# A change to a kernel

A Trainium2 kernel in Tile. Each change is traced through the code before it is run; then its result is given, and at the end why.

## The inputs

From the reference program:

~~~python
D_MODEL = 1024
BATCH = 1
SEQ = 256
DEPTH = 2
CTX_LEN = 256
GRID_W = 64
HEAD_DIM = 64
ROPE_BASE = 10000.0
N_MOD = 9
FFN_DIM = 2816
A_HEADS = 4
A_VDIM = 2 * HEAD_DIM
B_HEADS = 4
B_KDIM = 64
B_VDIM = 128
GATE_RANK = 16
GATE_TAU = 16.0
GLA_CHUNK = 64
C_HEADS = 8
C_KV_HEADS = 2
WINDOW = 128
Q_BLOCK = 128
KEY_SPAN = Q_BLOCK + 2 * WINDOW
NEG_INF = -1e30
MIX_SIZES = (A_HEADS * 2 * HEAD_DIM, A_HEADS * 2 * HEAD_DIM, A_HEADS * A_VDIM,
             B_HEADS * B_KDIM, B_HEADS * B_KDIM, B_HEADS * B_VDIM, 2 * GATE_RANK, B_HEADS * B_VDIM,
             C_HEADS * HEAD_DIM, C_KV_HEADS * HEAD_DIM, C_KV_HEADS * HEAD_DIM, 3 * D_MODEL)
IN_COLS = sum(MIX_SIZES)
SPLITS = tuple(int(s) for s in np.cumsum(MIX_SIZES)[:-1])
kernel_name = 'hybrid_prefix_dit_block'
_first_inputs = setup_inputs
_narrow_inputs = setup_inputs
~~~

The reference program's inputs, by name, type and shape:

~~~text
x: float32 [1, 256, 1024]
c: float32 [1, 1024]
ctx: float32 [1, 256, 1024]
c_ctx: float32 [1024]
w_ada: float32 [2, 1024, 9216]
b_ada: float32 [2, 9216]
norm_g: float32 [2, 3, 1024]
w_ffn1_in: float32 [2, 1024, 5632]
w_ffn1_out: float32 [2, 2816, 1024]
w_ffn2_in: float32 [2, 1024, 5632]
w_ffn2_out: float32 [2, 2816, 1024]
w_mix_in: float32 [2, 1024, 6944]
diff_lambda: float32 [2, 4, 64]
diff_subln: float32 [2, 128]
gla_gate_w: float32 [2, 2, 16, 256]
gla_gate_b: float32 [2, 2, 256]
gla_norm: float32 [2, 128]
swa_sink: float32 [2, 8]
w_br_a: float32 [2, 512, 1024]
w_br_b: float32 [2, 512, 1024]
w_br_c: float32 [2, 512, 1024]
w_mix_out: float32 [2, 1024, 1024]
final_g: float32 [1024]
~~~

## The kernel

This version passes the check below. Parts that the changes do not touch are left out, as marked.

~~~python
import math
from collections import deque
from contextlib import ExitStack
import concourse.bass as bass
import concourse.tile as tile
from concourse import mybir
from concourse._compat import with_exitstack
F32 = mybir.dt.float32
F32R = mybir.dt.float32r
U32 = mybir.dt.uint32
ACTF = mybir.ActivationFunctionType
ALU = mybir.AluOpType
AX = mybir.AxisListType
D = 1024
KD = 8
T = 256
FFN = 2816
KF = FFN // 128
DEPTH = 2
EPS = 1e-6
AQ, AK, AV = 0, 512, 1024
BQ, BK, BV, GLOW, RR = 1536, 1792, 2048, 2560, 2592
CQ, CK = 3104, 3616
GATES = 3872
C_COS, C_SIN, C_TRI, C_WIN, C_ID = 0, 256, 512, 1024, 1280
C_COLS = 1408
N_STAGE, N_SPLIT = 6, 4
N_SLOT = 69
# ... lines 29 to 34 left out
class Ring:
    def __init__(self, pool, n, prefix):
        self.pool, self.prefix, self.count = pool, prefix, 0
        self.free = deque(f"{prefix}{i}" for i in range(n))
        self.n = n
        self.low = n
        self.held = {}
    def get(self, dtype=F32, shape=(128, 512)):
        assert self.free, f"{self.prefix}: none left"
        tag = self.free.popleft()
        self.low = min(self.low, len(self.free))
        self.count += 1
        t = self.pool.tile(list(shape), dtype, name=f"{self.prefix}_t{self.count}", tag=tag, bufs=1)
        self.held[id(t)] = (t, tag)
        return t
    def put(self, *tiles):
        for t in tiles:
            self.free.append(self.held.pop(id(t))[1])
class Unit:
    def __init__(self, src, shape, parts, split=True):
        self.src, self.shape, self.parts, self.split = src, shape, parts, split
        self.raw = self.hi = self.lo = None
        self.turned = 0
        self.far = False
class Halves:
    def __init__(self, views):
        self.views = views
    def __getitem__(self, at):
        p, k, c = at
        return self.views[k // 2][p, k % 2, c]
def f32(ap):
    return ap.bitcast(F32)
@with_exitstack
def trunk_kernel(ctx: ExitStack, tc: tile.TileContext, a: dict, out: bass.AP, dbg=None):
    nc = tc.nc
    const = ctx.enter_context(tc.tile_pool(name="const", bufs=1))
    wp = ctx.enter_context(tc.tile_pool(name="w", bufs=1))
    sp = ctx.enter_context(tc.tile_pool(name="s", bufs=1))
    small = ctx.enter_context(tc.tile_pool(name="small", bufs=4))
    pp = ctx.enter_context(tc.tile_pool(name="pp", bufs=1, space=bass.MemoryType.PSUM))
    dram = ctx.enter_context(tc.tile_pool(name="dram", bufs=1, space=bass.MemoryType.DRAM))
    ctx.enter_context(tc.manual_schedule())
    S = Ring(sp, N_SLOT, "s")
    P = Ring(pp, 8, "p")
    def mm(o, l, r, start=True, stop=True):
        nc.tensor.matmul(o, l, r, start=start, stop=stop)
    def mm3(o, lh, ll, rh, rl, start, stop):
        mm(o, lh, rh, start, False)
        mm(o, lh, rl, False, False)
        mm(o, ll, rh, False, stop)
    def act(o, i, f, **kw):
        nc.scalar.activation(out=o, in_=i, func=f, **kw)
    def tt(o, x, y, op):
        nc.vector.tensor_tensor(out=o, in0=x, in1=y, op=op)
    def stt(o, x, s, y, op0, op1):
        nc.vector.scalar_tensor_tensor(out=o, in0=x, scalar=s, in1=y, op0=op0, op1=op1)
    def split(src, hi, lo):
        act(hi, src, ACTF.Copy)
        tt(lo, src, f32(hi), ALU.subtract)
    def col(v, name):
        t = const.tile([128, 1], F32, name=name)
        nc.vector.memset(t, v)
        return t
    kf = const.tile([128, C_COLS], F32, name="kf")
# ... lines 99 to 105 left out
    ones_d = const.tile([128, 128], F32, name="ones_d")
    nc.vector.memset(ones_d, 1.0 / D)
    sc = const.tile([128, KD, 32], F32, name="sc")
    nc.vector.memset(sc, 0.0)
    pick = const.tile([128, 2, 32], F32, name="pick")
# ... lines 111 to 113 left out
    cols = [const.tile([128, 108], F32, name=f"cols{l}") for l in range(DEPTH)]
    mods = [const.tile([128, 9, KD, 2], F32, name=f"mods{l}") for l in range(DEPTH)]
    sink = const.tile([128, DEPTH, 8], F32, name="sink")
    lamb = const.tile([128, DEPTH], F32, name="lamb")
    NG, BADA, SUB, GN, FG = 0, 24, 96, 97, 98
    xt = [None] * KD
    hh = [None] * KD
    hl = [None] * KD
    raw = {}
    n_part = 0
    def first_loads():
        cr = raw["c"] = S.get()
        nc.sync.dma_start(out=cr[0:8, 0:128], in_=a["c"].rearrange("o (k p) -> (o k) p", p=128))
        nc.scalar.dma_start(out=cr[8:16, 0:128], in_=a["c_ctx"].rearrange("(k p) -> k p", p=128))
        nc.scalar.dma_start(out=kf[:, C_ID:C_ID + 128], in_=a["k_f"][:, C_ID:C_ID + 128])
        for l in range(DEPTH):
            r = raw["rows", l] = S.get()
            nc.gpsimd.dma_start(out=r[24:96, 0:128], in_=a["b_ada"][l].rearrange("(k p) -> k p", p=128))
            nc.gpsimd.dma_start(out=r[0:24, 0:128], in_=a["norm_g"][l].rearrange("n (k p) -> (n k) p", p=128))
            nc.gpsimd.dma_start(out=r[96:97, 0:128], in_=a["diff_subln"][l:l + 1, :])
            nc.gpsimd.dma_start(out=r[97:98, 0:128], in_=a["gla_norm"][l:l + 1, :])
            nc.gpsimd.dma_start(out=r[98:106, 0:128], in_=a["final_g"].rearrange("(k p) -> k p", p=128))
    def token_loads():
        for half in range(2):
            for t in range(4):
                r = raw["t", half, t] = S.get()
                src = a["x"] if t < 2 else a["ctx"]
                nc.sync.dma_start(out=r, in_=src[0, (t % 2) * 128:(t % 2 + 1) * 128, half * 512:(half + 1) * 512])
    def opening():
        cr = raw.pop("c")
        ps = P.get()
        nc.tensor.transpose(ps[:, 0:16], cr[0:16, 0:128], ident[0:16, 0:16])
        act(sc[:, :, 0:1], ps[:, 0:8].rearrange("p (k o) -> p k o", o=1), ACTF.Silu)
        act(sc[:, :, 1:2], ps[:, 8:16].rearrange("p (k o) -> p k o", o=1), ACTF.Silu)
        P.put(ps)
        S.put(cr)
        exp_ln_tables()
    def params(l):
        r = raw.pop(("rows", l))
        ps = P.get()
        nc.tensor.transpose(ps[:, 0:106], r[0:106, 0:128], ident[0:106, 0:106])
        nc.vector.tensor_copy(out=cols[l][:, 0:106], in_=ps[:, 0:106])
        P.put(ps)
        S.put(r)
    def tokens(k):
        half, j = divmod(k, 4)
        ps = P.get()
        for t in range(4):
            nc.tensor.transpose(ps[:, t * 128:(t + 1) * 128], raw["t", half, t][:, j * 128:(j + 1) * 128], ident)
        xt[k] = S.get()
        if k % 2:
            nc.vector.tensor_copy(out=xt[k], in_=ps)
        else:
            act(xt[k], ps, ACTF.Copy)
        square(k, slice(0, 2 * T), ps)
        P.put(ps)
        if j == 3:
            S.put(*[raw.pop(("t", half, t)) for t in range(4)])
    def side_loads():
        nc.sync.dma_start(out=kf[:, 0:C_ID], in_=a["k_f"][:, 0:C_ID])
        for l in range(DEPTH):
            nc.sync.dma_start(out=sink[:, l, :], in_=a["swa_sink"][l:l + 1, :].to_broadcast([128, 8]))
            lp = S.get()
            nc.sync.dma_start(
                out=lp[:, 0:256],
                in_=a["diff_lambda"][l].rearrange("(o i) d -> o (i d)", o=1).to_broadcast([128, 256]),
            )
            v = lp[:, 0:256].rearrange("p (i m d) -> p i m d", i=2, m=2)
            pr = lp[:, 256:384].rearrange("p (i d) -> p i d", i=2)
            tt(pr, v[:, :, 0, :], v[:, :, 1, :], ALU.mult)
            s = small.tile([128, 2], F32, name="lam_s")
            nc.vector.tensor_reduce(out=s, in_=pr, axis=AX.X, op=ALU.add)
            e = small.tile([128, 2], F32, name="lam_e")
            act(e, s, ACTF.Exp)
            lam_init = 0.8 - 0.6 * math.exp(-0.3 * l)
            stt(lamb[:, l:l + 1], e[:, 1:2], lam_init, e[:, 0:1], ALU.subtract, ALU.subtract)
            S.put(lp)
    ada_ps = {}
    def ada_product(l, i, k, w, b0=0, nb=KD):
        if k == 0:
            ada_ps[l, i] = P.get()
        ps = ada_ps[l, i]
# ... lines 196 to 202 left out
        if k == KD - 1:
            ada_done(l, i, ada_ps.pop((l, i)), b0, nb)
    def ada_done(l, i, ps, b0=0, nb=KD, streams_=2):
        tr = S.get()
        nc.vector.transpose(out=tr[:, 0:32 * nb], in_=ps[:, 0:32 * nb])
        P.put(ps)
        m = mods[l][:, i, b0:b0 + nb, 0:streams_]
        def wide(c0):
            c = cols[l][:, c0 + b0:c0 + b0 + nb]
            return c.rearrange("p (b o) -> p b o", o=1).to_broadcast([128, nb, streams_])
        tt(m, tr[:, 0:32 * nb].rearrange("p (b r) -> p b r", r=32)[:, :, 0:streams_], wide(BADA + 8 * i), ALU.add)
        S.put(tr)
        if i % 3 == 1:
            stt(m, m, 1.0, wide(NG + 8 * (i // 3)), ALU.add, ALU.mult)
        elif i in (2, 8):
            nc.vector.tensor_scalar_mul(out=m, in0=m, scalar1=0.5)
    ada_acc = {}
    def ada_step(l, i, k, w):
        ns = 1 if l == DEPTH - 1 and i >= 5 else 2
        if k == 0:
            ada_acc[l, i] = [[S.get(), S.get()] for _ in range(ns)]
        acc = ada_acc[l, i]
        for s in range(ns):
            eng = nc.vector
            for hf in range(2):
                o, x, c = acc[s][hf], w[:, 512 * hf:512 * hf + 512], sc[:, k, s:s + 1]
                if k == 0:
                    eng.tensor_scalar_mul(out=o, in0=x, scalar1=c)
                else:
                    eng.scalar_tensor_tensor(out=o, in0=x, scalar=c, in1=o, op0=ALU.mult, op1=ALU.add)
        if k == KD - 1:
            later(lambda: ada_sum(l, i, ns), 4)
    def ada_sum(l, i, ns):
        acc = ada_acc.pop((l, i))
        ps = P.get()
        for hf in range(2):
            for s in range(ns):
                v = acc[s][hf].rearrange("p (b g c) -> p b g c", g=4, c=32)
                for g in range(4):
                    mm(ps[32 * g:32 * g + 32, 128 * hf:128 * hf + 128].rearrange("p (b c) -> p b c", c=32),
                       pick[:, s, :], v[:, :, g, :], s == 0, s == ns - 1)
        for a_ in acc:
            S.put(*a_)
        ada_done(l, i, ps, streams_=ns)
    def ada_units(l, i):
        def part(k):
            return lambda u: ada_step(l, i, k, u.raw)
        return [
            Unit(a["w_ada"][l, 128 * k:128 * k + 128, D * i:D * i + D], (1, D), [part(k)], split=False)
            for k in range(KD)
        ]
    def first_ada(b0):
        w = {}
        def load_(i, k):
            w[i, k] = S.get()
            c0 = D * i + 128 * b0
            nc.sync.dma_start(out=w[i, k], in_=a["w_ada"][0, 128 * k:128 * k + 128, c0:c0 + 512])
        def product(i, k):
            ada_product(0, i, k, w[i, k], b0, 4)
            S.put(w.pop((i, k)))
        ik = [(i, k) for i in (1, 0) for k in range(KD)]
        return [lambda x=x: load_(*x) for x in ik], [lambda x=x: product(*x) for x in ik]
    def exp_ln_tables():
        nc.scalar.preload_act_table_set("natural_log_exp_and_others")
    def streams(n):
        return [(s, slice(T * s, T * s + T)) for s in range(n // T)]
    st = {}
    put_off = deque()
    def later(f, parts=1):
        put_off.append((n_part + parts, f))
    def square(m, c, x=None):
        x = x or xt[m]
        if m == 0:
            if c.start == 0:
                st["sq"] = S.get()
            act(st["sq"][:, c], x[:, c], ACTF.Square)
        else:
            sq = S.get()
            act(sq[:, c], x[:, c], ACTF.Square)
            tt(st["sq"][:, c], st["sq"][:, c], sq[:, c], ALU.add)
            S.put(sq)
    def rstd_of(ps, c, o, scale=1.0):
        act(o[:, c], ps[:, c], ACTF.Ln, bias=eps, scale=scale)
        act(o[:, c], o[:, c], ACTF.Exp, scale=-0.5)
    def scale_of(c):
        if c.start == 0:
            st["r"] = S.get()
        ps = P.get()
        mm(ps[:, c], ones_d, st["sq"][:, c])
        rstd_of(ps, c, st["r"])
        P.put(ps)
    def modulate(l, ni, ss, ks, beside=False):
        todo = []
        for k, s in ((k, s) for k in ks for s in ss):
            c = slice(T * s, T * s + T)
            if s == 0 and beside:
                hh[k] = S.get(F32R)
                hl[k] = hh[k][:, T:2 * T]
            elif s == 0:
                hh[k], hl[k] = S.get(F32R), S.get(F32R)
            t, shift = S.get(), mods[l][:, 3 * ni, k, s:s + 1]
            stt(t[:, c], xt[k][:, c], mods[l][:, 3 * ni + 1, k, s:s + 1], st["r"][:, c], ALU.mult, ALU.mult)
            act(hh[k][:, c], t[:, c], ACTF.Identity, bias=shift)
            todo.append((k, c, t, shift))
        for k, c, t, shift in todo:
            stt(hl[k][:, c], t[:, c], shift, f32(hh[k][:, c]), ALU.add, ALU.subtract)
            S.put(t)
    def norm_over():
        S.put(st["r"], st["sq"])
    def norm(l, ni, s, n):
        scale_of(slice(T * s, T * s + T))
        modulate(l, ni, (s,), range(KD), n == T)
        if T * s + T == n:
            norm_over()
    def drop_h(beside=False):
        for k in range(KD):
            S.put(hh[k])
            if not beside:
                S.put(hl[k])
    def wblock(w, r0, nk, c0, nc_):
        return w[r0:r0 + 128 * nk, c0:c0 + nc_].rearrange("(k p) c -> p k c", p=128)
    def residual(l, i, m, c, ps, wide=False):
        for s in range(c.start // T, c.stop // T):
            cs = slice(T * s, T * s + T)
            stt(xt[m][:, cs], ps[:, cs], mods[l][:, i, m, s:s + 1], xt[m][:, cs], ALU.mult, ALU.add)
            if wide:
                stt(xt[m][:, cs], ps[:, T:2 * T], mods[l][:, i, m, s:s + 1], xt[m][:, cs], ALU.mult, ALU.add)
    def fm_units(w, c0, width, n, done, rh=None, kd=KD, r0=0, by_stream=False, turned=0, wide=False):
        rh = rh or (lambda k: (hh[k], hl[k]))
        box = {}
        units = []
        nm = (width + 127) // 128
        cols_ = [slice(0, T), slice(T, n)] if by_stream and n > T else [slice(0, n)]
        for k0 in range(0, kd, 4):
            nk = min(4, kd - k0)
            def part(m, c, k0=k0, nk=nk):
                def go(u):
                    if k0 == 0 and c.start == 0:
                        box[m] = P.get()
                    ps = box[m]
                    cs = slice(128 * m, min(128 * m + 128, width))
                    o = ps[0:cs.stop - cs.start, c]
                    if wide:
                        for k in range(nk):
                            h = rh(k0 + k)[0]
                            mm(ps, u.hi[:, k, cs], h, k0 + k == 0, False)
                            mm(ps[:, 0:T], u.lo[:, k, cs], h[:, 0:T], False, k0 + k == kd - 1)
                    for k in range(0 if wide else nk):
                        h = rh(k0 + k)[0]
                        mm(o, u.hi[:, k, cs], h[:, c], k0 + k == 0, False)
                        mm(o, u.lo[:, k, cs], h[:, c], False, False)
                    for k in range(0 if wide else nk):
                        mm(o, u.hi[:, k, cs], rh(k0 + k)[1][:, c], False, k0 + k == kd - 1)
                    def out_():
                        if by_stream == "twice":
                            done(m, ps, c)
                        elif c.stop == n:
                            done(m, ps, slice(0, n))
                        if c.stop == n:
                            P.put(ps)
                    return k0 + nk == kd and out_
                return go
            u = Unit(wblock(w, r0 + 128 * k0, nk, c0, width), (nk, width), [part(m, c) for c in cols_ for m in range(nm)])
            u.cost = nk * nm * n
            u.turned = turned
            units.append(u)
        return units
    def across(before, between, norm_of, after, n):
        seq = []
        if n == T:
            for u in after:
                u.far = True
            u = after[0]
            seq += before + [("prep", u)] + between + [("split", u), lambda: norm_of(0), ("split", after[1])]
            return seq + [("part", u, p) for p in u.parts] + after[1:]
        def parts(us, s, then=None, at=1):
            for i, u in enumerate(us):
                if s == 0:
                    seq.append(("prep", u))
                h = len(u.parts) // 2
                seq.extend(("part", u, p) for p in u.parts[h * s:h * s + h])
                if then and i + 1 == at:
                    seq.append(then)
            return not us and then and seq.append(then)
        for u in after:
            u.far = True
        seq.extend(("split", u) for u in after[:2])
        parts(before, 0)
        parts(before, 1, lambda: norm_of(0), 1)
        seq.extend(("split", u) for u in after[2:])
        seq.extend(between)
        parts(after, 0, lambda: norm_of(1), 2)
        parts(after, 1)
        return seq
    def ffn(l, w_in, w_out, n, gi, after, by_stream=True):
        first, units, last = [], [], []
        wide = n == T
        bounds = [0, KF] if wide else [0, 12, KF]
        for p0, p1 in zip(bounds, bounds[1:]):
            gs = {}
            for b in range(p0, p1, 2):
                sil = {}
                def up(m, ps, c, sil=sil):
                    sil[m] = S.get()
                    if wide:
                        act(sil[m][:, c], ps[:, c], ACTF.Copy)
                        tt(sil[m][:, c], sil[m][:, c], ps[:, T:2 * T], ALU.add)
                        act(sil[m][:, c], sil[m][:, c], ACTF.Silu)
                    else:
                        act(sil[m][:, c], ps[:, c], ACTF.Silu)
                def gate(m, ps, c, b=b, sil=sil, gs=gs):
                    s = sil.pop(m)
                    if wide:
                        act(s[:, T:2 * T], ps[:, c], ACTF.Copy)
                        tt(s[:, T:2 * T], s[:, T:2 * T], ps[:, T:2 * T], ALU.add)
                        tt(s[:, c], s[:, c], s[:, T:2 * T], ALU.mult)
                        g = S.get(F32R)
                        gs[b + m] = (g, g[:, T:2 * T])
                    else:
                        tt(s[:, c], s[:, c], ps[:, c], ALU.mult)
                        gs[b + m] = (S.get(F32R), S.get(F32R))
                    split(s[:, c], gs[b + m][0][:, c], gs[b + m][1][:, c])
                    S.put(s)
                us = fm_units(w_in[l], 128 * b, 256, n, up, by_stream=by_stream and b == 0, wide=wide)
                us += fm_units(w_in[l], FFN + 128 * b, 256, n, gate, by_stream=by_stream and b == 0, wide=wide)
                if b == 0:
                    first = us
                else:
                    units += us
            if p1 == KF:
                units += [lambda: drop_h(wide), exp_ln_tables]
            for cb in range(0, KD, 2):
                end = p1 == KF and cb == KD - 2
                def down(m, ps, c, cb=cb, done=p1 == KF):
                    residual(l, gi, cb + m, c, ps, wide)
                    if done:
                        after(cb + m, c)
                us = fm_units(
                    w_out[l], 128 * cb, 256, n, down, rh=lambda k, gs=gs, p0=p0: gs[p0 + k], kd=p1 - p0, r0=128 * p0,
                    by_stream=end and "twice", wide=wide,
                )
                if end:
                    last = us
                else:
                    units += us
            def free(gs=gs):
                for t in gs.values():
                    S.put(*t[0:1 if wide else 2])
            if p1 < KF:
                units.append(free)
        return first, units, last, free
    def mixer(l, n):
        w = a["w_mix_in"][l]
        lam_init = 0.8 - 0.6 * math.exp(-0.3 * l)
        subg = small.tile([128, 1], F32, name="subg")
        lags_a, lags_c, weights = ((LAGS_A0, LAGS_C0, WEIGHTS0), (LAGS_A1, LAGS_C1, WEIGHTS1))[l]
        aq, ak, av = {}, {}, {}
        bq, bk, bv, bkt = {}, {}, {}, {}
        cq, ck, cv, rr = {}, {}, {}, {}
        glow = {}
        la, kd = {}, {}
        oh = {}
        def rope(ps, nq):
            q, r = S.get(), S.get()
            for g in range(0, 128, 32):
                tt(r[g:g + 32, 0:T], ps[g ^ 32:(g ^ 32) + 32, 0:T], sin[g ^ 32:(g ^ 32) + 32], ALU.mult)
            tt(q[:, 0:T], ps[:, 0:T], cos, ALU.mult)
            if nq > T:
                act(q[:, T:nq], ps[:, T:nq], ACTF.Copy)
            nc.gpsimd.tensor_tensor(out=q[:, 0:T], in0=q[:, 0:T], in1=r[:, 0:T], op=ALU.subtract)
            S.put(r)
            return q
        def keep(dst, b, nq, made):
            def done(m, ps, c):
                q = rope(ps, nq)
                later(lambda: dst.update({b + m: made(q)}), 2 + m)
            return done
        def tm_units(c0, dst):
            box = {}
            units = []
            for k0 in range(0, KD, 2):
                def part(t, k0=k0):
                    def go(u):
                        if k0 == 0:
                            box[t] = P.get()
                        ps = box[t]
                        ts = slice(128 * t, 128 * t + 128)
                        for k in range(2):
                            mm3(ps, hh[k0 + k][:, ts], hl[k0 + k][:, ts], u.hi[:, k, :], u.lo[:, k, :],
                                k0 + k == 0, k0 + k == KD - 1)
                        def out_():
                            dst[t] = S.get()
                            act(dst[t], ps, ACTF.Copy)
                            P.put(ps)
                        return k0 + 2 == KD and out_
                    return go
                units.append(Unit(wblock(w, 128 * k0, 2, c0, 512), (2, 512), [part(t) for t in range(4)]))
                units[-1].cost = 8 * 512
            return units
        def twice(dst, b, nq):
            def done(m, ps, c):
                for i in range(2):
                    h = 2 * (b + m) + i
                    dst[h] = S.get()
                    act(dst[h][0:64, 0:nq], ps[64 * i:64 * i + 64, 0:nq], ACTF.Copy)
                    nc.gpsimd.tensor_copy(out=dst[h][64:128, 0:nq], in_=dst[h][0:64, 0:nq])
            return done
        def bk_done(m, ps, c):
            twice(bk, 0, 2 * T)(m, ps, c)
        def bk_tokens():
            for i in range(2):
                pt = P.get()
                for j in range(2):
                    for h in range(4):
                        nc.tensor.transpose(
                            pt[:, 256 * j + 64 * h:256 * j + 64 * h + 64],
                            bk[h][0:64, 128 * (2 * i + j):128 * (2 * i + j) + 128], ident[0:64, 0:64],
                        )
                bkt[i] = S.get()
                act(bkt[i], pt, ACTF.Copy)
                P.put(pt)
        def ckv_done(m, ps, c):
            if m == 0:
                q = rope(ps, 2 * T)
                def keys():
                    for kv in range(2):
                        home = slice(64 * kv, 64 * kv + 64)
                        kh, kl = ck[kv] = S.get(F32R), S.get(F32R)
                        for i in range(2):
                            act(kh[64 * i:64 * i + 64, :], q[home, :], ACTF.Copy)
                        for i in range(2):
                            nc.gpsimd.tensor_tensor(
                                out=kl[64 * i:64 * i + 64, :], in0=q[home, :], in1=f32(kh[home, :]), op=ALU.subtract)
                    S.put(q)
# ... lines 537 to 540 left out
                def values():
                    pt = P.get()
                    for t in range(4):
                        nc.tensor.transpose(pt[:, 128 * t:128 * t + 128], v[:, 128 * t:128 * t + 128], ident)
                    S.put(v)
                    cv[0] = S.get()
                    act(cv[0], pt, ACTF.Copy)
                    P.put(pt)
                later(values)
        def gate_weights():
            g = glow["w"] = S.get()
            nc.gpsimd.memset(g[0:33, :], 0.0)
            v = g.rearrange("p (h d e) -> p h d e", h=4, d=2)
            for d in range(2):
                nc.gpsimd.dma_start(
                    out=v[16 * d:16 * d + 16, :, d, :], in_=a["gla_gate_w"][l, d].rearrange("r (h e) -> r h e", e=64))
                nc.gpsimd.dma_start(
                    out=v[32:33, :, d, :], in_=a["gla_gate_b"][l, d:d + 1].rearrange("o (h e) -> o h e", e=64))
        def glow_done(m, ps, c):
            glow[0] = S.get()
            act(glow[0][0:32, :], ps[0:32, :], ACTF.Copy)
            nc.vector.memset(glow[0][32:33, :], 1.0)
        def r_done(b):
            def done(m, ps, c):
                t = S.get()
                sigmoid(t, ps, n)
                rr[b + m] = S.get()
                tt(rr[b + m][:, 0:n], t[:, 0:n], ps[:, 0:n], ALU.mult)
                S.put(t)
            return done
        def sigmoid(o, ps, n):
            act(o[:, 0:n], ps[:, 0:n], ACTF.Exp, scale=-1.0)
            act(o[:, 0:n], o[:, 0:n], ACTF.Ln, bias=one)
            act(o[:, 0:n], o[:, 0:n], ACTF.Exp, scale=-1.0)
        def keys_of(s):
            return (0, 512) if s == 0 else (T, T)
        def transposed(p, nk):
            pt = P.get()
            for t in range(nk // 128):
                nc.tensor.transpose(pt[:, 128 * t:128 * t + 128], p[:, 128 * t:128 * t + 128], ident)
            S.put(p)
            o = S.get()
            act(o[:, 0:nk], pt[:, 0:nk], ACTF.Copy)
            P.put(pt)
            return o
        def head_norm(po, n, gcol, o, mul=None):
            sq = S.get()
            act(sq[:, 0:n], po[:, 0:n], ACTF.Square)
            return sq
        def halves(q):
            qs = [S.get(F32R) for _ in range(2)]
            for m in range(2):
                r, o = slice(64 * m, 64 * m + 64), slice(64 - 64 * m, 128 - 64 * m)
                act(qs[m][r, 0:n], q[r, 0:n], ACTF.Copy)
                nc.gpsimd.tensor_tensor(out=qs[m][o, 0:n], in0=q[r, 0:n], in1=f32(qs[m][r, 0:n]), op=ALU.subtract)
            S.put(q)
            return qs
        def doubled(k):
            kh, kl = [S.get(F32R) for _ in range(2)], [S.get(F32R) for _ in range(2)]
            for m in range(2):
                r, o = slice(64 * m, 64 * m + 64), slice(64 - 64 * m, 128 - 64 * m)
                act(kh[m][r, :], k[r, :], ACTF.Copy)
                nc.vector.tensor_copy(out=kh[m][o, :], in_=k[r, :])
                nc.vector.memset(f32(kl[m][o, :]), 0.0)
                nc.gpsimd.tensor_tensor(out=kl[m][r, :], in0=k[r, :], in1=f32(kh[m][r, :]), op=ALU.subtract)
            S.put(k)
            return kh, kl
        def score(o, q, c, kh, kl):
            mm(o, q[:, c], kh, True, False)
            mm(o, q[:, c], kl, False, True)
        def a_items():
            o_ps = {}
            def item(h, s, qb, first, last):
# ... lines 614 to 616 left out
                def s0():
# ... lines 618 to 623 left out
                    v = small.tile([128, 8], F32, name="av_s")
# ... lines 625 to 639 left out
                def s1():
                    box["t"] = transposed(box["p"], nk)
                def s2():
                    if first:
                        o_ps[h] = P.get()
                    for t in range(nk // 128):
                        mm(o_ps[h][:, c], av[k0 // 128 + t][:, 128 * h:128 * h + 128],
                           box["t"][:, 128 * t:128 * t + 128], t == 0, t == nk // 128 - 1)
                    S.put(box["t"])
                    if last:
                        box["sq"] = head_norm(o_ps[h], n, None, None)
                def s3():
                    if last:
                        finish_head(o_ps[h], box["sq"], subg, None, "a", h)
# ... lines 654 to 677 left out
        def c_items():
            o_ps = {}
            def item(hp, s, qb, first, last):
# ... lines 681 to 684 left out
                def s0():
# ... lines 686 to 691 left out
                    v = small.tile([128, 12], F32, name="cv_s")
# ... lines 693 to 712 left out
                def s1():
                    box["t"] = [transposed(p, nk) for p in box["p"]]
# ... lines 715 to 740 left out
                def s0():
                    ps = P.get()
                    mm(ps, glow[0][0:33, ts], glow["w"][0:33, :])
                    e = S.get()
                    act(e, ps, ACTF.Abs)
                    act(e, e, ACTF.Exp, scale=-1.0)
                    act(e, e, ACTF.Ln, bias=one)
                    la[t] = S.get()
                    stt(la[t], ps, 0.0, e, ALU.min, ALU.subtract)
                    P.put(ps)
                    S.put(e)
# ... lines 752 to 811 left out
                    def state(d, ch):
                        return sts[ch // 4][64 * d:64 * d + 64, 128 * (ch % 4):128 * (ch % 4) + 128]
# ... lines 814 to 843 left out
                def s3():
                    finish_head(box["po"], box["sq"], cols[l][:, GN:GN + 1], rr.pop(h), "b", h)
                return [s0, s1, s2, s3]
            return items, [head(h) for h in range(4)]
        def turns(items, lags=(0, 1, 2, 3)):
            out_ = []
            for t in range(len(items) + max(lags[len(i) - 1] for i in items)):
                fs = []
                for s in range(max(len(i) for i in items) - 1, -1, -1):
                    i = t - lags[s]
                    if 0 <= i < len(items) and s < len(items[i]):
                        fs.append(items[i][s])
                out_.append(lambda fs=fs: [f() for f in fs])
            return out_
        def and_then(ts, *more):
            return ts[:-1] + [lambda: [f() for f in (ts[-1], *more)]]
        ys = {}
        def merge_units(br, bi, w_br):
            units = []
            for mb in range(0, KD, 2):
                sg = {}
                def gate(m, ps, c, sg=sg):
                    sg[m] = S.get()
                    sigmoid(sg[m], ps, n)
# ... lines 868 to 888 left out
                if mb == 0:
                    units.append("need " + br)
                units += fm_units(w_br, 128 * mb, 256, n, branch, rh=lambda k: oh[br, k], kd=4)
            def free():
                for h in range(4):
                    S.put(*oh[br, h])
            return units + [free]
        def spread(units, groups):
            todo = deque((g, t, wt) for g, (ts, wt) in groups.items() for t in ts)
            whole = sum(wt for _, _, wt in todo)
            ends = max(i for i, u in enumerate(units) if isinstance(u, str) and u.startswith("need"))
            cost = sum(u.cost for u in units[:ends] if isinstance(u, Unit))
            may, out_, gone, put = set(), [], 0.0, 0.0
            def pop():
                nonlocal put
                _, t, wt = todo.popleft()
                put += wt
                out_.append(t)
            for u in units:
                if isinstance(u, str):
                    what, g = u.split()
                    if what == "may":
                        may.add(g)
                    else:
                        while any(x[0] == g for x in todo):
                            pop()
                elif not isinstance(u, Unit):
                    out_.append(u)
                else:
                    out_.append(("prep", u))
                    for f in u.parts:
                        out_.append(("part", u, f))
                        gone += u.cost / len(u.parts)
                        while todo and todo[0][0] in may and put / whole < gone / cost:
                            pop()
            return out_ + [t for _, t, _ in todo]
        def scaled_subln():
            nc.vector.tensor_scalar_mul(out=subg, in0=cols[l][:, SUB:SUB + 1], scalar1=1.0 - lam_init)
        def free_a():
            for t in range(4):
                S.put(av.pop(t))
        def free_c():
            S.put(*ck.pop(0), *ck.pop(1), cv.pop(0))
        def free_b():
            S.put(bkt.pop(0), bkt.pop(1))
            for t in range(4):
                S.put(bv.pop(t))
        def free_la():
            for t in range(4):
                S.put(la.pop(t), kd.pop(t))
        away = []
        def send():
            for k in range(KD):
                d = dram.tile([128, n], F32, name=f"x{l}{k}", tag=f"x{k}", bufs=1)
                nc.sync.dma_start(out=d, in_=xt[k][:, 0:n])
                S.put(xt[k])
                away.append(d)
        def fetch():
            for k in range(KD):
                xt[k] = S.get()
                nc.sync.dma_start(out=xt[k][:, 0:n], in_=away[k])
        prog = [scaled_subln, send]
        first = fm_units(w, AK, 256, 2 * T, keep(ak, 0, 2 * T, doubled), by_stream=True, turned=256)
        first += fm_units(w, AK + 256, 256, 2 * T, keep(ak, 2, 2 * T, doubled), by_stream=True, turned=256)
        p1 = []
        for b in range(0, 4, 2):
            p1 += fm_units(w, AQ + 128 * b, 256, n, keep(aq, b, n, halves), turned=256)
        p1 += tm_units(AV, av)
        prog += p1
        p2 = fm_units(w, CK, 256, 2 * T, ckv_done, turned=128)
        for b in range(0, 4, 2):
            p2 += fm_units(w, CQ + 128 * b, 256, n, keep(cq, b, n, halves), turned=256)
        p2 += glow_units(w, glow_done) + ["may c"]
        p2 += fm_units(w, BK, 256, 2 * T, bk_done)
        p2 += [lambda: later(bk_tokens)]
        p2 += fm_units(w, BQ, 256, n, twice(bq, 0, n))
        p2 += tm_units(BV, bv)
        p2 += [gate_weights, "may B", "may b"]
        dec, heads = gla_items()
        p2 += merge_units("a", 0, a["w_br_a"][l])
        for b in range(0, 4, 2):
            p2 += fm_units(w, RR + 128 * b, 256, n, r_done(b))
        p2 += merge_units("c", 1, a["w_br_c"][l])
        p2 += merge_units("b", 2, a["w_br_b"][l])
        prog += spread(["may a"] + p2, {
            "a": (and_then(turns(a_items(), lags_a), free_a), weights[0]),
            "c": (and_then(turns(c_items(), lags_c), free_c), weights[1]),
            "B": (and_then(turns(dec), lambda: S.put(glow.pop(0), glow.pop("w"))), weights[2]),
            "b": (and_then(turns(heads), free_b, free_la), weights[3]),
        })
        prog += [fetch, drop_h]
        last, early, late = [], [], []
        for cb in range(0, KD, 2):
            end = cb == KD - 2
            def fin(m, ps, c, cb=cb):
                residual(l, 5, cb + m, c, ps)
                square(cb + m, c)
            us = fm_units(
                a["w_mix_out"][l], 128 * cb, 256, n, fin, rh=lambda k: ys[k], by_stream=end and "twice")
            if end:
                last = us
            else:
                early.append(us[0])
                late.append(us[1])
                if cb >= (2 if n > T else 4):
                    prog += early + late
                    early, late = [], []
        def free_y():
            for k in range(KD):
                S.put(*ys[k])
        return first, prog, last, free_y
    def glow_units(w, done):
        box = {}
        def go(u):
            ps = P.get()
            for k in range(KD):
                mm3(ps[0:32, :], u.hi[:, k, :], u.lo[:, k, :], hh[k], hl[k], k == 0, k == KD - 1)
            done(0, ps, None)
            P.put(ps)
        u = Unit(wblock(w, 0, KD, GLOW, 32), (KD, 32), [go])
        u.cost = KD * 2 * T
        return [u]
    fin = {"t": [], "xg": {}}
    def to_out(m, c):
        square(m, c)
        xg = fin["xg"][m] = S.get()
        nc.vector.tensor_scalar_mul(out=xg[:, c], in0=xt[m][:, c], scalar1=cols[0][:, FG + m:FG + m + 1])
        if m >= 2:
            turned(m - 2)
    def turned(m):
        if m % 4 == 0:
            fin["t"].append([P.get(), P.get()])
        xg = fin["xg"].pop(m)
        for t in range(2):
            nc.tensor.transpose(
                fin["t"][m // 4][t][:, 128 * (m % 4):128 * (m % 4) + 128], xg[:, 128 * t:128 * t + 128], ident)
        S.put(xg)
    def final():
        turned(6)
        turned(7)
        r = small.tile([128, 2], F32, name="final_r")
        ps = P.get()
        for t in range(2):
            mm(ps[:, 2 * t:2 * t + 2], st["sq"][:, 128 * t:128 * t + 128], ones_d[:, 0:2])
        act(r, ps[:, 0:4].rearrange("p (t o) -> p t o", o=2)[:, :, 0], ACTF.Ln, bias=eps)
        act(r, r, ACTF.Exp, scale=-0.5)
        for hf in range(2):
            for t in range(2):
                o = S.get()
                if t:
                    nc.vector.tensor_scalar_mul(out=o, in0=fin["t"][hf][t], scalar1=r[:, t:t + 1])
                    nc.sync.dma_start(out=out[128 * t:128 * t + 128, 512 * hf:512 * hf + 512], in_=o)
                else:
                    act(o, fin["t"][hf][t], ACTF.Copy, scale=r[:, t:t + 1])
                    nc.scalar.dma_start(out=out[128 * t:128 * t + 128, 512 * hf:512 * hf + 512], in_=o)
    def mixed(units, fill, every=1):
        fill = list(fill)
        out_, seen = [], 0
        for u in units:
            out_.append(u)
            if isinstance(u, Unit):
                seen += 1
                if seen % every == 0 and fill:
                    out_.append(fill.pop(0))
        return out_ + fill
    N2 = 2 * T
    def ada_of(l, which):
        return [u for i in which for u in ada_units(l, i)]
    f1 = [ffn(l, a["w_ffn1_in"], a["w_ffn1_out"], N2, 2, square, l > 0) for l in range(DEPTH)]
    f2 = [ffn(0, a["w_ffn2_in"], a["w_ffn2_out"], N2, 8, square), ffn(1, a["w_ffn2_in"], a["w_ffn2_out"], T, 8, to_out)]
    mx = [mixer(0, N2), mixer(1, T)]
    (early_loads, early), (late_loads, late) = (first_ada(b) for b in (0, 4))
    up, gate, up2 = f1[0][0][0:2], f1[0][0][2:4], f1[0][1][0:2]
    firsts = [up[0], gate[0], up2[0]]
    for u in firsts:
        u.far = True
    prog = [opening] + [lambda k=k: tokens(k) for k in range(KD)] + late_loads[0:8] + [lambda: ahead(3)] + late_loads[8:]
    prog += early[0:7] + [lambda: [params(l) for l in range(DEPTH)]]
    prog += early[7:13] + [("split", up[0]), lambda: scale_of(slice(0, 2 * T))] + early[13:]
    prog += [
        lambda: modulate(0, 0, (0, 1), range(4)), ("split", gate[0]), ("split", up2[0]),
        up[0], *late[0:8], gate[0], *late[8:],
        lambda: modulate(0, 0, (0, 1), range(4, 8)), norm_over, up2[0], up[1], gate[1], up2[1],
    ]
    prog += mixed(f1[0][1][2:], [side_loads] + ada_of(0, (2, 4, 3, 5, 7, 6, 8)))
    prog += across(f1[0][2], [f1[0][3]], lambda s: norm(0, 1, s, N2), mx[0][0], N2)
    prog += mx[0][1]
    prog += across(mx[0][2], [mx[0][3]], lambda s: norm(0, 2, s, N2), f2[0][0], N2)
    prog += mixed(f2[0][1], ada_of(1, (1, 0, 2, 4, 3, 5, 7)))
    prog += across(f2[0][2], [f2[0][3]], lambda s: norm(1, 0, s, N2), f1[1][0], N2)
    prog += mixed(f1[1][1], ada_of(1, (6,)))
    prog += across(f1[1][2], [f1[1][3]], lambda s: norm(1, 1, s, N2), mx[1][0], N2)
    prog += mx[1][1]
    rest = ada_of(1, (8,))
    prog += across(mx[1][2], [mx[1][3]] + rest[:3], lambda s: norm(1, 2, s, T), f2[1][0], T)
    prog += mixed(f2[1][1], rest[3:], 2) + f2[1][2] + [f2[1][3], final]
    flat = []
    for p in prog:
        if isinstance(p, Unit):
            flat.append(("prep", p))
            flat += [("part", p, g) for g in p.parts]
        else:
            flat.append(p)
    todo = [p[1] for p in flat if isinstance(p, tuple) and p[0] == "prep"]
    left = {id(u): len(u.parts) for u in todo}
    ring = [u for u in todo if u.split and not u.far]
    def split_unit(u, src, hi, lo):
        t = u.turned
        if t:
            v = src[:, :, 0:t].rearrange("p k (h a s f) -> p k h s a f", a=2, s=2, f=16)
            vh = hi[:, :, 0:t].rearrange("p k (h s a f) -> p k h s a f", a=2, s=2, f=16)
            vl = lo[:, :, 0:t].rearrange("p k (h s a f) -> p k h s a f", a=2, s=2, f=16)
            for s in range(2):
                split(v[:, :, :, s], vh[:, :, :, s], vl[:, :, :, s])
        if t < u.shape[1]:
            split(src[:, :, t:], hi[:, :, t:], lo[:, :, t:])
    def load(u):
        nk, ncol = u.shape
        t = wp.tile([128, 1024], F32, name=f"wr{n_load}", tag="wr", bufs=N_STAGE)
        if u.split:
            u.raw = t[:, 0:nk * ncol].rearrange("p (k c) -> p k c", k=nk)
        else:
            u.raw = t
        nc.sync.dma_start(out=u.raw, in_=u.src)
    def part(u):
        nk, ncol = u.shape
        if u.far:
            u.bufs = [[S.get(F32R) for _ in range(2)] for _ in range(2)]
            views = [[b.rearrange("p (k c) -> p k c", k=2) for b in pair] for pair in u.bufs]
            u.hi, u.lo = (Halves(v) for v in views)
            for i in range(2):
                split_unit(u, u.raw[:, 2 * i:2 * i + 2], views[0][i], views[1][i])
        else:
            th = wp.tile([128, 1024], F32R, name=f"wh{n_ring}", tag="wh", bufs=N_SPLIT)
            tl = wp.tile([128, 1024], F32R, name=f"wl{n_ring}", tag="wl", bufs=N_SPLIT)
            u.hi = th[:, 0:nk * ncol].rearrange("p (k c) -> p k c", k=nk)
            u.lo = tl[:, 0:nk * ncol].rearrange("p (k c) -> p k c", k=nk)
            split_unit(u, u.raw, u.hi, u.lo)
    def raw_is_over(u):
        return u.hi is not None if u.split else not left[id(u)]
    parted = [u for u in todo if u.split]
    for i, u in enumerate(parted):
        u.at = i
    n_ring = n_load = over = n_part = 0
    def ahead(upto=len(todo)):
        nonlocal n_load, n_ring, over
        while True:
            if n_load < upto and (n_load < N_STAGE or raw_is_over(todo[n_load - N_STAGE])):
                load(todo[n_load])
                n_load += 1
            elif over < len(parted) and not left[id(parted[over])]:
                over += 1
            elif (
                n_ring < len(ring) and ring[n_ring].raw is not None and ring[n_ring].at < over + N_SPLIT
                and (n_ring < N_SPLIT or not left[id(ring[n_ring - N_SPLIT])])
            ):
                part(ring[n_ring])
                n_ring += 1
            else:
                break
    first_loads()
# ... lines 1150 to 1155 left out
    for p in flat:
        if callable(p):
            p()
        elif p[0] == "split":
            if p[1].raw is not None:
                part(p[1])
        elif p[0] == "part":
            n_part += 1
            while put_off and put_off[0][0] < n_part:
                put_off.popleft()[1]()
            u = p[1]
            if u.far and u.hi is None:
                part(u)
            end = p[2](u)
            left[id(u)] -= 1
            if u.far and not left[id(u)]:
                S.put(*u.bufs[0], *u.bufs[1])
            ahead()
            if end:
                end()
_INS = ['x', 'c', 'ctx', 'c_ctx', 'w_ada', 'b_ada', 'norm_g', 'w_ffn1_in', 'w_ffn1_out', 'w_ffn2_in', 'w_ffn2_out',
        'w_mix_in', 'diff_lambda', 'diff_subln', 'gla_gate_w', 'gla_gate_b', 'gla_norm', 'swa_sink',
        'w_br_a', 'w_br_b', 'w_br_c', 'w_mix_out', 'final_g']
def constants():
# ... lines 1180 to 1182 left out
    colm = np.tile(np.arange(64, dtype=np.float32), T // 64)
# ... lines 1184 to 1187 left out
    f[:, C_COS:C_COS + T] = np.tile(np.cos(ang), (2, 1))
    f[:, C_SIN:C_SIN + T] = np.tile(sign * np.sin(ang), (2, 1))
    i = np.arange(128)
    same = (i[:, None] // 64) == (i[None, :] // 64)
# ... lines 1192 to 1198 left out
def kernel(**inputs):
# ... lines 1200 to 1208 left out
    for name, v in given.items():
        arrays[f"in_{name}_dram"] = v
        aps[name] = nc.dram_tensor(f"in_{name}_dram", v.shape, _mybir.dt.from_np(v.dtype), kind="ExternalInput").ap()
    out = nc.dram_tensor("out_0_dram", (T, D), F32, kind="ExternalOutput").ap()
# ... lines 1213 to 1217 left out
~~~

## The check

Each version is built for the chip and then run in the instruction-level simulator with its race detector on. The run must end, and the outputs must be finite and agree with the reference within bounds. A version can fail by a data race, a semaphore race, a deadlock, NaN or inf, wrong values, a read of memory that it has not written, or a refusal by the build. The simulator fills memory that was never written with NaN and refuses most reads of bytes that still belong to an earlier tile. Tile gives a tile its slot at its first write; tiles of one tag take their slots in the order in which the code first writes them, while other ready work may be reordered; a deadlock over slots is found when the kernel is built.

## Change 1, to the kernel above

~~~diff
--- before.py
+++ after.py
@@ -231,7 +231,7 @@
                 else:
                     eng.scalar_tensor_tensor(out=o, in0=x, scalar=c, in1=o, op0=ALU.mult, op1=ALU.add)
         if k == KD - 1:
-            later(lambda: ada_sum(l, i, ns), 4)
+            later(lambda: ada_sum(l, i, ns), 4 if ns == 2 else 10)
     def ada_sum(l, i, ns):
         acc = ada_acc.pop((l, i))
         ps = P.get()
@@ -292,6 +292,9 @@
         rstd_of(ps, c, st["r"])
         P.put(ps)
     def modulate(l, ni, ss, ks, beside=False):
+        def low(k, c, t, shift):
+            stt(hl[k][:, c], t[:, c], shift, f32(hh[k][:, c]), ALU.add, ALU.subtract)
+            S.put(t)
         todo = []
         for k, s in ((k, s) for k in ks for s in ss):
             c = slice(T * s, T * s + T)
@@ -304,14 +307,15 @@
             stt(t[:, c], xt[k][:, c], mods[l][:, 3 * ni + 1, k, s:s + 1], st["r"][:, c], ALU.mult, ALU.mult)
             act(hh[k][:, c], t[:, c], ACTF.Identity, bias=shift)
             todo.append((k, c, t, shift))
-        for k, c, t, shift in todo:
-            stt(hl[k][:, c], t[:, c], shift, f32(hh[k][:, c]), ALU.add, ALU.subtract)
-            S.put(t)
+            if beside and len(todo) > 1:
+                low(*todo.pop(0))
+        for x in todo:
+            low(*x)
     def norm_over():
         S.put(st["r"], st["sq"])
     def norm(l, ni, s, n):
         scale_of(slice(T * s, T * s + T))
-        modulate(l, ni, (s,), range(KD), n == T)
+        modulate(l, ni, (s,), range(KD))
         if T * s + T == n:
             norm_over()
     def drop_h(beside=False):
@@ -372,9 +376,13 @@
         if n == T:
             for u in after:
                 u.far = True
-            u = after[0]
-            seq += before + [("prep", u)] + between + [("split", u), lambda: norm_of(0), ("split", after[1])]
-            return seq + [("part", u, p) for p in u.parts] + after[1:]
+            after = [after[i] for i in (0, 2, 1, 3)]
+            seq += [("prep", u) for u in before + after] + [("split", u) for u in after[:2]]
+            seq += [("part", u, p) for u in before for p in u.parts]
+            seq += [("split", u) for u in after[2:]] + between
+            ps = [("part", u, p) for u in after for p in u.parts]
+            seq += ps[:3] + [lambda: scale_of(slice(0, T)), ps[3], lambda: norm_of(range(0, 4)), ps[4]]
+            return seq + [lambda: norm_of(range(4, 8))] + ps[5:] + [norm_over, free_ey]
         def parts(us, s, then=None, at=1):
             for i, u in enumerate(us):
                 if s == 0:
@@ -394,6 +402,19 @@
         parts(after, 0, lambda: norm_of(1), 2)
         parts(after, 1)
         return seq
+    ey = {}
+    def before_norm(l, ni):
+        for k in range(KD):
+            ey[k] = (S.get(F32R), S.get(F32R))
+            shift = mods[l][:, 3 * ni, k, 0:1].to_broadcast([128, 2])
+            split(shift, ey[k][0][:, T:T + 2], ey[k][1][:, T:T + 2])
+    def scaled(l, ni, k):
+        g, (h, lo) = mods[l][:, 3 * ni + 1, k, 0:1], ey[k]
+        act(h[:, 0:T], xt[k][:, 0:T], ACTF.Copy, scale=g)
+        stt(lo[:, 0:T], xt[k][:, 0:T], g, f32(h[:, 0:T]), ALU.mult, ALU.subtract)
+    def free_ey():
+        for k in range(KD):
+            S.put(*ey.pop(k))
     def ffn(l, w_in, w_out, n, gi, after, by_stream=True):
         first, units, last = [], [], []
         wide = n == T
@@ -410,6 +431,22 @@
                         act(sil[m][:, c], sil[m][:, c], ACTF.Silu)
                     else:
                         act(sil[m][:, c], ps[:, c], ACTF.Silu)
+                def up_early(m, ps, c, sil=sil):
+                    s, bias = S.get(), small.tile([128, 1], F32, name="bias")
+                    nc.vector.tensor_copy(out=bias, in_=ps[:, T:T + 1])
+                    tt(s[:, 0:T], ps[:, 0:T], st["r"][:, 0:T], ALU.mult)
+                    act(s[:, 0:T], s[:, 0:T], ACTF.Silu, bias=bias)
+                    sil[m] = s
+                def gate_early(m, ps, c, sil=sil, gs=gs):
+                    s, g, bias = sil.pop(m), S.get(), small.tile([128, 1], F32, name="bias")
+                    nc.vector.tensor_copy(out=bias, in_=ps[:, T:T + 1])
+                    tt(g[:, 0:T], ps[:, 0:T], st["r"][:, 0:T], ALU.mult)
+                    stt(s[:, 0:T], g[:, 0:T], bias, s[:, 0:T], ALU.add, ALU.mult)
+                    S.put(g)
+                    h = S.get(F32R)
+                    gs[m] = (h, h[:, T:2 * T])
+                    split(s[:, 0:T], gs[m][0][:, 0:T], gs[m][1][:, 0:T])
+                    S.put(s)
                 def gate(m, ps, c, b=b, sil=sil, gs=gs):
                     s = sil.pop(m)
                     if wide:
@@ -425,7 +462,10 @@
                     S.put(s)
                 us = fm_units(w_in[l], 128 * b, 256, n, up, by_stream=by_stream and b == 0, wide=wide)
                 us += fm_units(w_in[l], FFN + 128 * b, 256, n, gate, by_stream=by_stream and b == 0, wide=wide)
-                if b == 0:
+                if b == 0 and n == T:
+                    first = fm_units(w_in[l], 0, 256, T + 2, up_early, rh=lambda k: ey[k])
+                    first += fm_units(w_in[l], FFN, 256, T + 2, gate_early, rh=lambda k: ey[k])
+                elif b == 0:
                     first = us
                 else:
                     units += us
@@ -434,12 +474,12 @@
             for cb in range(0, KD, 2):
                 end = p1 == KF and cb == KD - 2
                 def down(m, ps, c, cb=cb, done=p1 == KF):
-                    residual(l, gi, cb + m, c, ps, wide)
+                    residual(l, gi, cb + m, c, ps, wide and cb < KD - 2)
                     if done:
                         after(cb + m, c)
                 us = fm_units(
                     w_out[l], 128 * cb, 256, n, down, rh=lambda k, gs=gs, p0=p0: gs[p0 + k], kd=p1 - p0, r0=128 * p0,
-                    by_stream=end and "twice", wide=wide,
+                    by_stream=end and "twice", wide=wide and not end,
                 )
                 if end:
                     last = us
@@ -976,12 +1016,14 @@
             "B": (and_then(turns(dec), lambda: S.put(glow.pop(0), glow.pop("w"))), weights[2]),
             "b": (and_then(turns(heads), free_b, free_la), weights[3]),
         })
-        prog += [fetch, drop_h]
+        prog += [fetch, drop_h] + [lambda: before_norm(l, 2)] * (n == T)
         last, early, late = [], [], []
         for cb in range(0, KD, 2):
             end = cb == KD - 2
             def fin(m, ps, c, cb=cb):
                 residual(l, 5, cb + m, c, ps)
+                if n == T:
+                    scaled(l, 2, cb + m)
                 square(cb + m, c)
             us = fm_units(
                 a["w_mix_out"][l], 128 * cb, 256, n, fin, rh=lambda k: ys[k], by_stream=end and "twice")
@@ -1079,9 +1121,8 @@
     prog += mixed(f1[1][1], ada_of(1, (6,)))
     prog += across(f1[1][2], [f1[1][3]], lambda s: norm(1, 1, s, N2), mx[1][0], N2)
     prog += mx[1][1]
-    rest = ada_of(1, (8,))
-    prog += across(mx[1][2], [mx[1][3]] + rest[:3], lambda s: norm(1, 2, s, T), f2[1][0], T)
-    prog += mixed(f2[1][1], rest[3:], 2) + f2[1][2] + [f2[1][3], final]
+    prog += across(mx[1][2], [mx[1][3]], lambda ks: modulate(1, 2, (0,), ks, True), f2[1][0], T)
+    prog += mixed(f2[1][1], ada_of(1, (8,)), 2) + f2[1][2] + [f2[1][3], final]
     flat = []
     for p in prog:
         if isinstance(p, Unit):
~~~

### Trace

1. The hunks, in order.
   - (a) `later(..., 4 if ns == 2 else 10)` delays the one-stream ada sums.
   - (b) `modulate` gains `low`, which interleaves the `hl` writes when `beside`.
   - (c) `norm` no longer passes `beside`.
   - (d) `across` for `n == T` gets a new order, with `scale_of`, `norm_of(range)`, `norm_over` and `free_ey`.
   - (e) New `ey`, `before_norm`, `scaled` and `free_ey` use 16 S slots.
   - (f) New `up_early` and `gate_early` use a small tag "bias"; `first` is built with n = 258.
   - (g) The last down block (cb = 6) of the wide ffn becomes non-wide.
   - (h) The mixer calls `before_norm` and `scaled` when n == T.
   - (i) The tail program is rebuilt; all of ada 8 moves into `mixed`.

2. Hunk (a). `put_off` is a FIFO tested by `put_off[0][0] < n_part`, so a +10 entry can hold back the entries behind it. Is any result then late? One-stream sums are l = 1, i = 5, 7, 6, 8.
   - `f2[0][1]` has 20 + 12 + 20 + 9 = 61 units, and 56 ada units follow its first 56. After ada 7's last part come 5 units of 2 parts, so its sum runs at the first part of the following `across`.
   - `mods` 7 is first read in `scaled`, a whole ffn and mixer later.
   - Ada 6 ends within the first 8 or so units of `f1[1][1]`.
   - Ada 8 ends by about unit 16 of the 40 up and gate units in `f2[1][1]`, and `mods` 8 is read by `residual` only after those 40.
   - The sum takes one bank in an `across` that then holds about two; eight exist.

3. Hunks (b) and (c). For `beside`, `hl[k] = hh[k][:, T:2 * T]` is set before `low` runs. For `range(0, 4)`, trip k = 0 leaves one entry; trip k = 1 pops k = 0, writes `hl[0]` and puts its `t`; the final loop does k = 3. Each `t` is put once, after its last read. `norm` is now called only with N2, where beside was already false.

4. Hunk (e), bytes. The matmuls read `ey[k]` columns 0:258.
   - `scaled` writes h[:, 0:T] and lo[:, 0:T]; `before_norm` writes T:T+2 of both through `split`. Nothing in 0:258 is unwritten.
   - `before_norm` stands after `drop_h` and before the mix_out units, so `ey[k]` exists when `fin` calls `scaled`. It reads `mods` 6, finished in `f1[1][1]`.
   - `act(..., Copy, scale=g)` with a [128, 1] scale already occurs in `final`, and the Trainium skill allows a per-partition pointer scale. All operands start at partition 0, so the quadrant hazard for two SBUF inputs does not arise.

5. Hunk (f), shapes. With by_stream false, `cols_ = [slice(0, 258)]`, `o = ps[0:128, 0:258]`, which is 1032 bytes, inside one 2 KiB bank. `c.stop == n` holds at 258, so `done` and `P.put` both run. The group starts at k0 + k == 0 and stops at k = 7, one bank per m, so no second group clears its bits. The 258 columns are F32R, written by ScalarE and VectorE.

6. The algebra. The unit computes W·(x·g) in columns 0:T and W·shift in column T. `up_early` forms ps·r, then Silu with bias, which equals W·(x·g·r + shift), because `r` varies only along tokens and is equal on all partitions (`ones_d` product). `gate_early` computes (g + bias)·s by `ALU.add, ALU.mult`. The values agree with the former `norm` path.

7. Hunk (d), order. `first` is [up k0, up k4, gate k0, gate k4]; (0, 2, 1, 3) gives up k0, gate k0, up k4, gate k4, so `ps` holds 8 parts.
   - Is `st["r"]` written before `up_early`? `scale_of` follows ps[2]; the first `up_early` comes with ps[4]. Yes.
   - Is `st["sq"]` complete then? The `before` parts are cb = 6 and finish m = 6, 7 earlier. Yes.
   - `norm_over` follows ps[7], and a part's `end()` runs before the next flat entry, so both `gate_early` reads of `r` come first. `modulate` reads `r` earlier too.
   - Banks: 4 for the after units plus 1 for `scale_of`.

8. Staging. Preps are listed in the order in which parts run, so `todo` matches. after[3] is todo index 5 past before[0]; its load needs the unit before before[0] to have been split, and that unit has run. A "split" with `raw` None is skipped and done at "part". The far splits use S slots, not the ring, and the ring condition `at < over + N_SPLIT` advances because parts finish in order. No circular wait appears.

9. Slots. At the split of after[2:], before `free_y`: xt 8, ys 16, ey 16, far 16, sq 1, a temporary or two: about 58 of 69. After `free_y`: 8 + 16 + 16 + 2 + hh 8 + t 2, plus a few sil and gs, about 58 at most. All `put` calls are matched: `free_ey` for ey, `drop_h(True)` for hh only, `free` for `t[0:1]`.

10. SBUF bytes per partition: 69·2048 = 141312; w 14·4096 = 57344; printed consts 5632 + 512 + 1024 + 256 + 864 + 1152 + 64 + 8 = 9512. That gives 208168 of about 212992 (208 KiB). Small tags take a few hundred bytes more; "bias" adds four tiles of at most a 32-byte pad, 128 bytes. The tag needs four tiles, at most three alive at once (two up biases end at once), so 4 bufs suffice. Left-out consts are not visible, but the growth is small.

11. Hunk (g). For cb = 6, `rh` gives `(h, h[:, T:2T])`; the non-wide path does hi·h, lo·h and hi·l over columns 0:T, all written by `split`. `residual` with wide false reads only ps[:, 0:T], which matches. For cb < 6 both flags stay wide. gs[0] and gs[1] come from `gate_early` under the same keys, in the same layout.

12. Table switches: `scale_of` uses Ln and Exp, then Silu follows; a load is placed before any activation that needs one, so at worst this costs time.

13. Weighing. No step leads to a failure. The riskiest new access is the read of `ey` columns 256:258 with `st["r"]` in the early outputs; it is closed by `split(shift, ey[k][0][:, T:T + 2], ...)` and by `scale_of` standing before ps[4]. Remaining doubt lies in builder checks and the unprinted const tiles. The forecast is a pass.

Verdict before the run: it passes the check (chance of passing: 84 in 100).

### Result

The version passed the check. It also gave the right result on a Trainium2 chip.

## Why change 1 passed

A near version deadlocked:

~~~text
DeadlockException: Deadlock detected!
Tile s_t973_14241 (needed by I-14242, InstTensorTensor from kernel.py::88) is waiting for a slot of tag 's65' of pool 's' (bufs=1); all of that tag's slots are held by s_t903_13680.
Tile wr415_14284 (needed by I-14285, InstDMACopy from kernel.py::1152) is waiting for a slot of tag 'wr' of pool 'w' (bufs=6); all of that tag's slots are held by wr409_13971, wr410_14012, wr411_14065, wr412_14118, wr413_14188, wr414_14238.
If the tiles on a line above must be live at the same time, raise bufs= for their tag or give some of them another tag.
  line 1253, in kernel: with _tile.TileContext(nc) as tc:
~~~

From that version to this one:

~~~diff
--- before.py
+++ after.py
@@ -377,4 +377,5 @@
             for u in after:
                 u.far = True
+            after = [after[i] for i in (0, 2, 1, 3)]
             seq += [("prep", u) for u in before + after] + [("split", u) for u in after[:2]]
             seq += [("part", u, p) for u in before for p in u.parts]
~~~

The easiest place to break is `st["r"]` in `up_early`: `tt(s[:, 0:T], ps[:, 0:T], st["r"][:, 0:T], ALU.mult)`. The new scale is made only by `lambda: scale_of(slice(0, T))` after `ps[:3]`. With `after = [after[i] for i in (0, 2, 1, 3)]` the parts are up k0 (2), gate k0 (2), up k4 (2), gate k4 (2), so the first finished product is `ps[4]`, after `scale_of`.

Without that line `ps[2]` is the second half of up for m = 0. Its `up_early` runs before `scale_of`, and `st["r"]` still names the tile of `norm(1, 1, ...)`, which `norm_over` has put back without clearing the entry. A slot is freed only after every access to its tile, so this late reader keeps the old tile alive through the whole second mixer.

The message fits: `s_t973` waits for tag 's65', held by `s_t903`, 70 gets earlier. By the unit counts `wr415` is about the 17th unit of the second mixer, so `s_t903` is likely the old scale and `s_t973` likely a `rope` tile, written first by `tt`. The 'wr' line likely follows from the same stop. The message names neither role. The rule comes from the code's order and from the tile release rule.

The trace in hindsight. The forecast was right. Step 7 decided it: it asked whether `st["r"]` is written before `up_early` and closed it with the reordering (0, 2, 1, 3) and `scale_of` standing before ps[4]. That is the very order the near version lacks, though the trace did not say that a stale entry would hold a slot and stop the build. The recount agrees: 61 and 56 units in step 2, 57 slots plus temporaries and 208168 bytes in steps 9 and 10. The result settles the doubts left in step 13, the builder's checks and the unprinted const tiles. No verdict rested on left-out lines.

To carry over. When work is moved ahead of the step that makes a shared tile held in a dictionary, number the parts and check that the first reader comes after the new write: an entry that was put back but not cleared makes the reader use the old tile and keeps its slot taken.
